# A change to a kernel

A Trainium2 kernel in Tile for eight cores. Each change is traced through the code before it is run; then its result is given, and at the end why.

## The inputs

From the reference program:

~~~python
D_MODEL = 1024
BATCH = 1
SEQ = 512
DEPTH = 1
N_GROUPS_A = 8
GROUP_DIM_A = 64
WIDTH_A = N_GROUPS_A * GROUP_DIM_A
CHUNK = 128
N_HEADS_B = 8
HEAD_DIM_B = 64
WIDTH_B = N_HEADS_B * HEAD_DIM_B
MOBA_BLOCK = 256
MOBA_TOPK = 3
Q_BLOCK = 64
ROPE_THETA = 10000.0
D_FF = 2816
CONV_WIDTH = 3
DEEPNORM_ALPHA = (2.0 * DEPTH) ** 0.25
DEEPNORM_BETA = (8.0 * DEPTH) ** -0.25
LN_EPS = 1e-5
PROJ_WIDTH = 2 * WIDTH_A + 3 * WIDTH_B + 2 * D_MODEL
kernel_name = "hybrid_sgu_moba_convffn_deepnorm"
_first_inputs = setup_float32
_narrow_inputs = setup_float32
~~~

## The kernel

This version passes the check below. Lines that stand in the diff are not repeated here, as marked.

~~~python
import numpy as np
import ml_dtypes
from concourse import mybir
import concourse.bass as bass
ALU = mybir.AluOpType
ACTF = mybir.ActivationFunctionType
AX = mybir.AxisListType
BF = mybir.dt.bfloat16
F32 = mybir.dt.float32
G8 = [list(range(8))]
CORES = ("core_a", "core_b", "hbm")
# ... lines 12 to 182 stand in the diff
            nc.vector.bn_aggr(out=mv[:, t, :], in_=stv[:, :, t, :])
        ve = T([128, 4], F32, "ve")
# ... lines 185 to 201 stand in the diff
        vn = T([128, 4, 64], BF, "vn")
        for t in range(4):
            nc.vector.tensor_scalar(out=vn[:, t, :], in0=vu[:, t, 0:64], scalar1=mv[:, t, 0:1], scalar2=rs[:, t:t + 1],
                                    op0=ALU.subtract, op1=ALU.mult)
        nc.vector.tensor_mul(out=vn[:], in0=vn[:], in1=gs[:].unsqueeze(1).to_broadcast([128, 4, 64]))
# ... lines 207 to 275 stand in the diff
            ps_p = PS([128, 2], F32, "ps_p" + nm)
            nc.tensor.matmul(ps_p[:], lhsT=pair[:], rhs=s2[:], start=True, stop=True)
            mu = T([128, 2], F32, "mu" + nm)
# ... lines 279 to 321 stand in the diff
            nc.vector.tensor_mul(out=hd[:].rearrange("p r t -> p (r t)"), in0=ga[0:m, :], in1=cc[1][0:m, :])
# ... lines 323 to 339 stand in the diff
~~~

## The check

Each version is built for the chip and then run in the instruction-level simulator with its race detector on. The run must end, and the outputs must be finite and agree with the reference within bounds. A version can fail by a data race, a semaphore race, a deadlock, NaN or inf, wrong values, a read of memory that it has not written, or a refusal by the build. The simulator fills memory that was never written with NaN and refuses most reads of bytes that still belong to an earlier tile. Tile gives a tile its slot at its first write; tiles of one tag take their slots in the order in which the code first writes them, while other ready work may be reordered; a deadlock over slots is found when the kernel is built. The race detector takes semaphore waits and drains, with what follows from them, as order. Queue order serves between TensorE's matmuls and transposes, except in the row-tile case below; on another engine it does not order a compute instruction's write after an earlier compute instruction's read, whatever the distance. It also counts as data races, when nothing orders them, two engines on one PSUM bank and 32-partition quadrant, reads included; two matmuls from different row tiles of one tiling mode into one bank and quadrant; and two Pool instructions in which different Q7 cores both read or both write the same 16 partitions, the cores being counted from each operand's start partition. A wait on an engine's compute instruction covers its earlier compute instructions. Most reads of SBUF or PSUM bytes last written under another tensor's name are refused, padding included.

## Change 1, to the kernel above

~~~diff
--- before.py
+++ after.py
@@ -12,171 +12,224 @@
 ALPHA = 2.0 ** 0.25
 EPS = 1e-5
 NEG = -1e30
+DEPTH_Q = 4
 def input_shard_spec():
     return {
-        "x": (None, CORES, None),
         "sgu_ln_g": (None, CORES),
         "sgu_ln_b": (None, CORES),
         "w_spatial": (None, CORES, None, None),
         "b_spatial": (None, CORES, None),
+        "b_gate": (None, CORES),
     }
 def _consts():
     half = 32
     inv = 10000.0 ** (-np.arange(half, dtype=np.float64) / half)
-    ang = np.arange(512, dtype=np.float64)[:, None] * inv[None, :]
-    d = np.arange(64)
-    cos = np.cos(ang)[:, d % 32].T
-    sin = np.sin(ang)[:, d % 32].T
-    cos = np.concatenate([cos, cos], 0)
-    sin = np.concatenate([sin, sin], 0)
+    ang = (np.arange(512, dtype=np.float64)[:, None] * inv[None, :]).reshape(4, 128, 32).transpose(1, 0, 2)
+    cos, sin = np.cos(ang), np.sin(ang)
     ident = np.eye(128)
     p = np.arange(128)
     maskq = np.where(p[None, :] > p[:, None], NEG, 0.0)
     maskt = maskq.T
     tril_t = (p[:, None] <= p[None, :]).astype(np.float64)
-    perm = np.zeros((128, 128))
-    for blk in (0, 64):
-        for i in range(32):
-            perm[blk + 32 + i, blk + i] = -1.0
-            perm[blk + i, blk + 32 + i] = 1.0
     pair = 0.5 * ((p[:, None] % 64) == (p[None, :] % 64))
-    c1 = np.concatenate([ident, perm, cos, sin], 1)
+    c1 = np.concatenate([ident, cos.reshape(128, 128), sin.reshape(128, 128)], 1)
     c2 = np.concatenate([maskq, maskt, tril_t, pair], 1)
-    return c1.astype(ml_dtypes.bfloat16), c2.astype(ml_dtypes.bfloat16)
+    ind = np.zeros((8, 4, 128))
+    for v in range(4):
+        for h in range(2):
+            ind[2 * v + h, v, h * 64:(h + 1) * 64] = 1.0
+    return [a.astype(ml_dtypes.bfloat16) for a in (c1, c2, ind.reshape(8, 512))]
 def kernel(tc, ins, outs):
     nc = tc.nc
     out = outs[0]
-    c1_np, c2_np = _consts()
+    c1_np, c2_np, ind_np = _consts()
     c1_d = nc.inline_tensor(c1_np, name="const_one")
     c2_d = nc.inline_tensor(c2_np, name="const_two")
-    pid = nc.sync.partition_id()
-    with tc.sbuf_pool(name="sb", bufs=1) as sb, tc.psum_pool(name="ps", bufs=8) as pp:
+    ind_d = nc.inline_tensor(ind_np, name="const_ind")
+    with tc.sbuf_pool(name="sb", bufs=1) as sb, tc.psum_pool(name="ps", bufs=1) as pp:
         def T(shape, dt, name):
             return sb.tile(shape, dt, name=name)
-        def PS(shape, dt, name):
-            return pp.tile(shape, dt, name=name, tag="ps")
-        xs = T([64, 1024], BF, "xs")
-        nc.sync.dma_start(out=xs[:], in_=ins["x"][0])
-        c1 = T([128, 1280], BF, "c1")
+        def PS(shape, dt, name, tag="mm"):
+            return pp.tile(shape, dt, name=name, tag=tag, bufs={"mm": 4, "tr": 2, "acc": 2}[tag])
+        xb = T([128, 4, 1024], BF, "xb")
+        xin = ins["x"][0].rearrange("(t p) n -> p t n", p=128)
+        nc.sync.dma_start(out=xb[:, 0, :], in_=xin[:, 0, :])
+        c1 = T([128, 384], BF, "c1")
         nc.scalar.dma_start(out=c1[:], in_=c1_d[:])
-        ident, perm = c1[:, 0:128], c1[:, 128:256]
-        cos, sin = c1[:, 256:768], c1[:, 768:1280]
+        ident = c1[:, 0:128]
+        cosv = c1[:, 128:256].rearrange("p (t f) -> p t f", t=4)
+        sinv = c1[:, 256:384].rearrange("p (t f) -> p t f", t=4)
+        pid = nc.sync.partition_id()
         win = ins["w_in"][0].rearrange("(k p) n -> p k n", p=128)
+        w_va = T([128, 8, 128], BF, "w_va")
+        nc.sync.dma_start(out=w_va[:, :, 0:64], in_=win[:, :, bass.ds(pid * 64 + 512, 64)])
+        nc.sync.dma_start(out=w_va[:, :, 64:128], in_=win[:, :, bass.ds(pid * 64, 64)])
+        for t in range(1, 4):
+            nc.sync.dma_start(out=xb[:, t, :], in_=xin[:, t, :])
         w_qk = T([128, 8, 128], BF, "w_qk")
         nc.sync.dma_start(out=w_qk[:, :, 0:64], in_=win[:, :, bass.ds(pid * 64 + 1024, 64)])
         nc.sync.dma_start(out=w_qk[:, :, 64:128], in_=win[:, :, bass.ds(pid * 64 + 1536, 64)])
-        w_uv = T([128, 8, 192], BF, "w_uv")
-        nc.sync.dma_start(out=w_uv[:, :, 0:64], in_=win[:, :, bass.ds(pid * 64 + 512, 64)])
-        nc.sync.dma_start(out=w_uv[:, :, 64:128], in_=win[:, :, bass.ds(pid * 64, 64)])
-        nc.sync.dma_start(out=w_uv[:, :, 128:192], in_=win[:, :, bass.ds(pid * 64 + 2048, 64)])
-        w_g = T([128, 8, 2, 128], BF, "w_g")
-        nc.sync.dma_start(out=w_g[:, :, 0, :], in_=win[:, :, bass.ds(pid * 128 + 2560, 128)])
-        nc.sync.dma_start(out=w_g[:, :, 1, :], in_=win[:, :, bass.ds(pid * 128 + 3584, 128)])
+        w_v = T([128, 8, 64], BF, "w_v")
+        nc.sync.dma_start(out=w_v[:], in_=win[:, :, bass.ds(pid * 64 + 2048, 64)])
+        fifo = []
+        def bulk(o, i):
+            d = nc.sync.dma_start(out=o, in_=i)
+            if len(fifo) >= DEPTH_Q:
+                tc.add_manual_dep(fifo[-DEPTH_Q].ins, d.ins.name,
+                                  mybir.DependencyInfo(mybir.DependencyClass.Sync, mybir.DependencyReason.DATA),
+                                  reason="queue depth")
+            fifo.append(d)
         c2 = T([128, 512], BF, "c2")
-        nc.scalar.dma_start(out=c2[:], in_=c2_d[:])
+        bulk(c2[:], c2_d[:])
         maskq, maskt, trilt, pair_b = (c2[:, i * 128:(i + 1) * 128] for i in range(4))
         wsp = T([128, 128], BF, "wsp")
-        nc.gpsimd.dma_start(out=wsp[:], in_=ins["w_spatial"][0, 0])
+        nc.scalar.dma_start(out=wsp[:], in_=ins["w_spatial"][0, 0])
+        gs = T([128, 64], BF, "gs")
+        nc.scalar.dma_start(out=gs[:], in_=ins["sgu_ln_g"][0:1, :].to_broadcast([128, 64]))
+        bs_ = T([128, 64], BF, "bs_")
+        nc.scalar.dma_start(out=bs_[:], in_=ins["sgu_ln_b"][0:1, :].to_broadcast([128, 64]))
         rows = T([16, 352], BF, "rows")
         nc.vector.memset(rows[:], 0.0)
-        gs = T([128, 64], BF, "gs")
-        nc.gpsimd.dma_start(out=gs[:], in_=ins["sgu_ln_g"][0:1, :].to_broadcast([128, 64]))
-        bs_ = T([128, 64], BF, "bs_")
-        nc.gpsimd.dma_start(out=bs_[:], in_=ins["sgu_ln_b"][0:1, :].to_broadcast([128, 64]))
-        nc.sync.dma_start(out=rows[8:9, 0:128], in_=ins["b_gate"][0:1, bass.ds(pid * 128, 128)])
-        nc.sync.dma_start(out=rows[9:10, 0:128], in_=ins["b_gate"][0:1, bass.ds(pid * 128 + 1024, 128)])
-        nc.gpsimd.dma_start(out=rows[10:11, 0:128], in_=ins["b_spatial"][0])
-        nc.sync.dma_start(out=rows[0:3, :], in_=ins["conv_w"][0, :, bass.ds(pid * 352, 352)])
-        nc.sync.dma_start(out=rows[3:6, :], in_=ins["conv_w"][0, :, bass.ds(pid * 352 + 2816, 352)])
-        nc.sync.dma_start(out=rows[6:7, :], in_=ins["conv_b"][0:1, bass.ds(pid * 352, 352)])
-        nc.sync.dma_start(out=rows[7:8, :], in_=ins["conv_b"][0:1, bass.ds(pid * 352 + 2816, 352)])
+        nc.scalar.dma_start(out=rows[8:10, 0:128], in_=ins["b_gate"][0].rearrange("(g n) -> g n", g=2))
+        nc.scalar.dma_start(out=rows[10:11, 0:128], in_=ins["b_spatial"][0])
+        w_g = T([128, 8, 256], BF, "w_g")
+        for k in range(0, 8, 4):
+            bulk(w_g[:, k:k + 4, :], win[:, k:k + 4, bass.ds(pid * 256 + 2560, 256)])
+        w_a = T([128, 4, 1024], BF, "w_a")
+        wav = ins["w_branch_a"][0].rearrange("(k p) n -> p k n", p=128)
+        w_b = T([128, 4, 1024], BF, "w_b")
+        wbv = ins["w_branch_b"][0].rearrange("(k p) n -> p k n", p=128)
+        for k in range(4):
+            bulk(w_a[:, k, :], wav[:, k, :])
+        for k in range(4):
+            bulk(w_b[:, k, :], wbv[:, k, :])
         xr = T([128, 512], BF, "xr")
         for h in range(2):
-            nc.gpsimd.dma_start(out=xr[h * 64:(h + 1) * 64, :], in_=ins["x"][0, :, h * 512:(h + 1) * 512])
-        lnp = {}
-        for nm in ("ln1_g", "ln1_b", "ln2_g", "ln2_b"):
-            t = T([128, 512], BF, nm)
-            for h in range(2):
-                nc.gpsimd.dma_start(out=t[h * 64:(h + 1) * 64, :], in_=ins[nm][0:1, h * 512:(h + 1) * 512].to_broadcast([64, 512]))
-            lnp[nm] = t
-        w_a = T([128, 4, 1024], BF, "w_a")
-        nc.sync.dma_start(out=w_a[:], in_=ins["w_branch_a"][0].rearrange("(k p) n -> p k n", p=128))
-        w_b = T([128, 4, 1024], BF, "w_b")
-        nc.sync.dma_start(out=w_b[:], in_=ins["w_branch_b"][0].rearrange("(k p) n -> p k n", p=128))
+            bulk(xr[h * 64:(h + 1) * 64, :], ins["x"][0, bass.ds(pid * 64, 64), h * 512:(h + 1) * 512])
         w_o = T([128, 8, 1024], BF, "w_o")
-        nc.sync.dma_start(out=w_o[:], in_=ins["w_out"][0].rearrange("(k p) n -> p k n", p=128))
+        wov = ins["w_out"][0].rearrange("(k p) n -> p k n", p=128)
+        for k in range(8):
+            bulk(w_o[:, k, :], wov[:, k, :])
+        for i, (o, nm) in enumerate(((0, "conv_w"), (3, "conv_w"), (6, "conv_b"), (7, "conv_b"))):
+            off = 0 if i in (0, 2) else 2816
+            src = ins["conv_w"][0] if i < 2 else ins["conv_b"]
+            n = 3 if i < 2 else 1
+            nc.sync.dma_start(out=rows[o:o + n, :], in_=src[0:n, bass.ds(pid * 352 + off, 352)])
+        ind = T([8, 512], BF, "ind")
+        nc.scalar.dma_start(out=ind[:], in_=ind_d[:])
+        lnr = T([8, 512], BF, "lnr")
+        for v, nm in enumerate(("ln1_g", "ln1_b", "ln2_g", "ln2_b")):
+            nc.scalar.dma_start(out=lnr[2 * v:2 * v + 2, :], in_=ins[nm][0].rearrange("(h n) -> h n", h=2))
         w_up = T([128, 8, 704], BF, "w_up")
         wupr = ins["w_up"][0].rearrange("(k p) n -> p k n", p=128)
-        nc.sync.dma_start(out=w_up[:, :, 0:352], in_=wupr[:, :, bass.ds(pid * 352, 352)])
-        nc.sync.dma_start(out=w_up[:, :, 352:704], in_=wupr[:, :, bass.ds(pid * 352 + 2816, 352)])
+        for k in range(0, 8, 4):
+            for g in range(2):
+                bulk(w_up[:, k:k + 4, g * 352:(g + 1) * 352], wupr[:, k:k + 4, bass.ds(pid * 352 + 2816 * g, 352)])
         wdr = ins["w_down"][0].rearrange("(r f) n -> f r n", r=8)
         CH = [(0, 128), (128, 128), (256, 96)]
         w_d = []
         for c, (o, m) in enumerate(CH):
             t = T([m, 8, 1024], BF, f"w_d{c}")
-            for r0 in range(0, 8, 2):
-                nc.sync.dma_start(out=t[:, r0:r0 + 2, :], in_=wdr[o:o + m, r0:r0 + 2, :])
+            for r0 in range(8):
+                bulk(t[:, r0:r0 + 1, :], wdr[o:o + m, r0:r0 + 1, :])
             w_d.append(t)
+        V = T([128, 4, 65], BF, "V")
+        nc.gpsimd.memset(V[:, :, 64:65], 1.0)
+        nhalf = T([128, 4], F32, "nhalf")
+        nc.gpsimd.memset(nhalf[:], -0.5)
+        qkT = T([128, 2, 512], BF, "qkT")
+        nc.gpsimd.memset(qkT[64:128, :, :], 0.0)
         ones = T([128, 128], BF, "ones")
         nc.gpsimd.memset(ones[:], 1.0)
-        nhalf = T([128, 4], F32, "nhalf")
-        nc.gpsimd.memset(nhalf[:], -0.5)
-        qT = T([128, 512], BF, "qT")
-        kT = T([128, 512], BF, "kT")
-        nc.gpsimd.memset(qT[64:128, :], 0.0)
-        nc.gpsimd.memset(kT[64:128, :], 0.0)
-        V = T([128, 4, 65], BF, "V")
-        nc.gpsimd.memset(V[:, :, 64:65], 1.0)
         def bcast(name, o, i, kind, pat):
             with tc.collective(replica_groups=G8, shared_outs=[o], sems=1, stream=name) as cc:
                 (recv,) = cc.sems
                 inc = cc.remote_dma_broadcast_einops(o, i, remote_sem=recv, **{kind: pat})
                 cc.wait_inc(recv, inc, acquire=[o])
-        ps_x = PS([128, 8, 64], BF, "ps_x")
-        for k in range(8):
-            nc.tensor.transpose(ps_x[:, k, :], xs[:, k * 128:(k + 1) * 128], ident[0:64, 0:64])
-        xsT = T([128, 512], BF, "xsT")
-        nc.vector.tensor_copy(out=xsT[:], in_=ps_x[:].rearrange("p k t -> p (k t)"))
-        xT = T([128, 8, 8, 64], BF, "xT")
-        bcast("agx", xT[:], xsT[:].rearrange("p (k t) -> p k t", k=8), "repeat", "R p k t -> S p k R t")
-        xTv = xT[:].rearrange("p k r t -> p k (r t)")
-        ps_qk = PS([128, 512], F32, "ps_qk")
-        for k in range(8):
-            nc.tensor.matmul(ps_qk[:], lhsT=w_qk[:, k, :], rhs=xTv[:, k, :], start=k == 0, stop=k == 7)
-        qk = T([128, 512], BF, "qk")
-        nc.scalar.copy(out=qk[:], in_=ps_qk[:])
-        ps_rot = PS([128, 512], F32, "ps_rot")
-        nc.tensor.matmul(ps_rot[:], lhsT=perm, rhs=qk[:], start=True, stop=True)
-        qc = T([128, 512], BF, "qc")
-        nc.vector.tensor_mul(out=qc[:], in0=qk[:], in1=cos)
-        qs = T([128, 512], BF, "qs")
-        nc.vector.tensor_mul(out=qs[:], in0=ps_rot[:], in1=sin)
-        nc.vector.tensor_add(out=kT[0:64, :], in0=qc[64:128, :], in1=qs[64:128, :])
-        nc.vector.tensor_add(out=qT[0:64, :], in0=qc[0:64, :], in1=qs[0:64, :])
+        xT = T([128, 8, 512], BF, "xT")
         vu = T([128, 4, 128], BF, "vu")
-        for t2 in range(2):
-            ps_uv = PS([128, 2, 256], F32, f"ps_uv{t2}")
-            for t in range(2):
-                tt = t2 * 2 + t
-                for k in range(8):
-                    nc.tensor.matmul(ps_uv[:, t, 0:192], lhsT=xTv[:, k, tt * 128:tt * 128 + 128], rhs=w_uv[:, k, :],
-                                     start=(k == 0), stop=(k == 7))
-            nc.vector.tensor_copy(out=V[:, 2 * t2:2 * t2 + 2, 0:64], in_=ps_uv[:, :, 128:192])
-            nc.scalar.activation(out=vu[:, 2 * t2:2 * t2 + 2, :], in_=ps_uv[:, :, 0:128], func=ACTF.Gelu)
-        cw = []
-        for c, (o, m) in enumerate(CH):
-            ps_c = PS([128, 16], BF, f"ps_c{c}")
-            nc.tensor.transpose(ps_c[0:m, :], rows[:, o:o + m], ident[0:16, 0:16])
-            t = T([128, 16], F32, f"cw{c}")
-            nc.vector.tensor_copy(out=t[0:m, :], in_=ps_c[0:m, :])
-            cw.append(t)
-        bgh = T([128, 2], F32, "bgh")
-        nc.vector.tensor_scalar(out=bgh[:], in0=cw[0][:, 8:10], scalar1=0.5, scalar2=None, op0=ALU.mult)
         st = T([128, 4, 6], F32, "st")
         for t in range(4):
+            tok = slice(t * 128, t * 128 + 128)
+            for kh in range(2):
+                ps_x = PS([128, 4, 128], BF, f"ps_x{t}{kh}", "tr")
+                for k in range(4):
+                    kk = kh * 4 + k
+                    nc.tensor.transpose(ps_x[:, k, :], xb[:, t, kk * 128:(kk + 1) * 128], ident)
+                if kh == 0:
+                    nc.vector.tensor_copy(out=xT[:, kh * 4:kh * 4 + 4, tok], in_=ps_x[:])
+                else:
+                    nc.scalar.copy(out=xT[:, kh * 4:kh * 4 + 4, tok], in_=ps_x[:])
+            ps_vu = PS([128, 128], F32, f"ps_vu{t}")
+            for k in range(8):
+                nc.tensor.matmul(ps_vu[:], lhsT=xT[:, k, tok], rhs=w_va[:, k, :], start=k == 0, stop=k == 7)
+            nc.scalar.activation(out=vu[:, t, :], in_=ps_vu[:], func=ACTF.Gelu)
             nc.vector.bn_stats(out=st[:, t, :], in_=vu[:, t, 0:64])
         st_all = T([128, 8, 24], F32, "st_all")
         bcast("agst", st_all[:], st[:].rearrange("p a b -> p (a b)"), "repeat", "R p f -> S p R f")
+        qkr = T([128, 4, 2, 64], BF, "qkr")
+        for t2 in range(2):
+            tt = slice(t2 * 2, t2 * 2 + 2)
+            ps_qk = PS([128, 2, 128], F32, f"ps_qk{t2}")
+            for t in range(2):
+                tok = slice((t2 * 2 + t) * 128, (t2 * 2 + t) * 128 + 128)
+                for k in range(8):
+                    nc.tensor.matmul(ps_qk[:, t, :], lhsT=xT[:, k, tok], rhs=w_qk[:, k, :], start=k == 0, stop=k == 7)
+            qv = ps_qk[:].rearrange("p t (a f) -> p t a f", f=32)
+            rc = T([128, 2, 4, 32], BF, f"rc{t2}")
+            rsn = T([128, 2, 4, 32], BF, f"rsn{t2}")
+            nc.vector.tensor_mul(out=rc[:], in0=qv, in1=cosv[:, tt, :].unsqueeze(2).to_broadcast([128, 2, 4, 32]))
+            nc.vector.tensor_mul(out=rsn[:], in0=qv, in1=sinv[:, tt, :].unsqueeze(2).to_broadcast([128, 2, 4, 32]))
+            rc5 = rc[:].rearrange("p t (q h) f -> p (t q) h f", h=2)
+            rs5 = rsn[:].rearrange("p t (q h) f -> p (t q) h f", h=2)
+            o5 = qkr[:, tt, :, :].rearrange("p t q (h f) -> p (t q) h f", h=2)
+            nc.vector.tensor_sub(out=o5[:, :, 0, :], in0=rc5[:, :, 0, :], in1=rs5[:, :, 1, :])
+            nc.vector.tensor_add(out=o5[:, :, 1, :], in0=rc5[:, :, 1, :], in1=rs5[:, :, 0, :])
+            ps_q = PS([64, 2, 256], BF, f"ps_q{t2}", "tr")
+            for q in range(2):
+                for t in range(2):
+                    nc.tensor.transpose(ps_q[:, q, t * 128:t * 128 + 128], qkr[:, t2 * 2 + t, q, :], ident)
+            nc.scalar.copy(out=qkT[0:64, :, t2 * 256:t2 * 256 + 256], in_=ps_q[:])
+        qT, kT = qkT[:, 0, :], qkT[:, 1, :]
+        negm = T([128, 4], F32, "negm")
+        dg = T([128, 4, 128], BF, "dg")
+        def scores(i):
+            n = 128 * (i + 1)
+            ps_s = PS([128, 512], F32, f"ps_s{i}")
+            nc.tensor.matmul(ps_s[:, 0:n], lhsT=qT[:, i * 128:i * 128 + 128], rhs=kT[:, 0:n], start=True, stop=False, skip_group_check=True)
+            nc.tensor.matmul(ps_s[:, n - 128:n], lhsT=ident, rhs=maskq, start=False, stop=True, skip_group_check=True)
+            nc.vector.tensor_reduce(out=negm[:, i:i + 1], in_=ps_s[:, 0:n], axis=AX.X, op=ALU.max, negate=True)
+            nc.vector.tensor_scalar(out=dg[:, i, :], in0=ident, scalar1=negm[:, i:i + 1], scalar2=None, op0=ALU.mult)
+        order = (3, 2, 1, 0)
+        for i in order:
+            scores(i)
+        ps_v = PS([128, 4, 64], F32, "ps_v")
+        for t in range(4):
+            for k in range(8):
+                nc.tensor.matmul(ps_v[:, t, :], lhsT=xT[:, k, t * 128:t * 128 + 128], rhs=w_v[:, k, :], start=k == 0, stop=k == 7)
+        nc.scalar.copy(out=V[:, :, 0:64], in_=ps_v[:])
+        ps_y = PS([128, 4, 65], F32, "ps_y", "acc")
+        for i in order:
+            ps_t = PS([128, 4, 128], F32, f"ps_t{i}")
+            for j in range(i + 1):
+                nc.tensor.matmul(ps_t[:, j, :], lhsT=kT[:, j * 128:j * 128 + 128], rhs=qT[:, i * 128:i * 128 + 128],
+                                 start=j == 0, stop=False, skip_group_check=True)
+            nc.tensor.matmul(ps_t[:, i, :], lhsT=ident, rhs=maskt, start=False, stop=False, skip_group_check=True)
+            for j in range(i + 1):
+                nc.tensor.matmul(ps_t[:, j, :], lhsT=ones[:], rhs=dg[:, i, :], start=False, stop=j == i, skip_group_check=True)
+            pt = T([128, i + 1, 128], BF, f"pt{i}")
+            nc.scalar.activation(out=pt[:], in_=ps_t[:, 0:i + 1, :], func=ACTF.Exp, scale=0.125)
+            for j in range(i + 1):
+                nc.tensor.matmul(ps_y[:, i, :], lhsT=pt[:, j, :], rhs=V[:, j, :],
+                                 start=(j == 0 and i == order[0]), stop=(j == i), skip_group_check=True)
+        rinv = T([128, 4, 1], F32, "rinv")
+        nc.vector.reciprocal(out=rinv[:], in_=ps_y[:, :, 64:65])
+        yb = T([64, 4, 2, 64], BF, "yb")
+        for h in range(2):
+            hp = slice(h * 64, h * 64 + 64)
+            nc.vector.tensor_mul(out=yb[:, :, h, :], in0=ps_y[hp, :, 0:64], in1=rinv[hp].to_broadcast([64, 4, 64]))
+        yb_all = T([64, 8, 64], BF, "yb_all")
+        bcast("a2ayb", yb_all[:], yb[:].rearrange("p a b d -> p (a b) d"), "rearrange", "R p S f -> S p R f")
         mv = T([128, 4, 2], F32, "mv")
         stv = st_all[:].rearrange("p r (a b) -> p r a b", b=6)
         for t in range(4):
@@ -185,17 +238,7 @@
         nc.vector.tensor_scalar(out=ve[:], in0=mv[:, :, 1], scalar1=EPS, scalar2=None, op0=ALU.add)
         rs = T([128, 4], F32, "rs")
         nc.gpsimd.tensor_tensor(out=rs[:], in0=ve[:], in1=nhalf[:], op=ALU.pow)
-        gsend = T([128, 8, 2, 64], BF, "gsend")
-        for g in range(2):
-            ps_g = PS([128, 512], F32, f"ps_g{g}")
-            for k in range(8):
-                nc.tensor.matmul(ps_g[:], lhsT=w_g[:, k, g, :], rhs=xTv[:, k, :], start=k == 0, stop=k == 7)
-            nc.scalar.activation(out=gsend[:, :, g, :], in_=ps_g[:].rearrange("p (r t) -> p r t", r=8),
-                                 func=ACTF.Tanh, bias=bgh[:, g:g + 1], scale=0.5)
-        gall = T([128, 8, 2, 64], BF, "gall")
-        bcast("a2ag", gall[:].rearrange("p r a t -> p r (a t)"), gsend[:].rearrange("p r a t -> p r (a t)"),
-              "rearrange", "R p S f -> S p R f")
-        ps_w = PS([128, 128], BF, "ps_w")
+        ps_w = PS([128, 128], BF, "ps_w", "tr")
         nc.tensor.transpose(ps_w[:], wsp[:], ident)
         WT = T([128, 128], BF, "WT")
         nc.vector.tensor_mul(out=WT[:], in0=ps_w[:], in1=trilt)
@@ -207,69 +250,67 @@
         nc.vector.tensor_add(out=vn[:], in0=vn[:], in1=bs_[:].unsqueeze(1).to_broadcast([128, 4, 64]))
         ps_m = PS([128, 4, 64], F32, "ps_m")
         nc.tensor.matmul(ps_m[:], lhsT=WT[:], rhs=vn[:], start=True, stop=True)
+        cw = []
+        for c, (o, m) in enumerate(CH):
+            ps_c = PS([128, 16], BF, f"ps_c{c}", "tr")
+            nc.tensor.transpose(ps_c[0:m, :], rows[:, o:o + m], ident[0:16, 0:16])
+            t = T([128, 16], F32, f"cw{c}")
+            if c == 0:
+                bgh = T([128, 3], F32, "bgh")
+                nc.vector.tensor_copy(out=bgh[:], in_=ps_c[0:m, 8:11])
+                nc.vector.tensor_scalar(out=bgh[:, 0:2], in0=bgh[:, 0:2], scalar1=0.5, scalar2=None, op0=ALU.mult)
+            nc.vector.tensor_copy(out=t[0:m, 0:8], in_=ps_c[0:m, 0:8])
+            for s in (slice(3, 6), slice(7, 8)):
+                nc.vector.tensor_scalar(out=t[0:m, s], in0=t[0:m, s], scalar1=1.0 / ALPHA, scalar2=None, op0=ALU.mult)
+            cw.append(t)
         ya = T([64, 4, 2, 64], BF, "ya")
         for h in range(2):
             hp = slice(h * 64, h * 64 + 64)
-            nc.vector.scalar_tensor_tensor(out=ya[:, :, h, :], in0=ps_m[hp], scalar=cw[0][hp, 10:11], in1=vu[hp, :, 64:128],
+            nc.vector.scalar_tensor_tensor(out=ya[:, :, h, :], in0=ps_m[hp], scalar=bgh[hp, 2:3], in1=vu[hp, :, 64:128],
                                            op0=ALU.add, op1=ALU.mult)
         ya_all = T([64, 8, 64], BF, "ya_all")
         bcast("a2aya", ya_all[:], ya[:].rearrange("p a b d -> p (a b) d"), "rearrange", "R p S f -> S p R f")
-        negm = T([128, 4], F32, "negm")
-        dg = T([128, 512], BF, "dg")
-        for i in range(4):
-            n = 128 * (i + 1)
-            ps_s = PS([128, 512], F32, f"ps_s{i}")
-            nc.tensor.matmul(ps_s[:, 0:n], lhsT=qT[:, i * 128:i * 128 + 128], rhs=kT[:, 0:n], start=True, stop=False, skip_group_check=True)
-            nc.tensor.matmul(ps_s[:, n - 128:n], lhsT=ident, rhs=maskq, start=False, stop=True, skip_group_check=True)
-            nc.vector.tensor_reduce(out=negm[:, i:i + 1], in_=ps_s[:, 0:n], axis=AX.X, op=ALU.max, negate=True)
-            nc.vector.tensor_scalar(out=dg[:, i * 128:i * 128 + 128], in0=ident, scalar1=negm[:, i:i + 1], scalar2=None, op0=ALU.mult)
-        ps_y = PS([128, 4, 65], F32, "ps_y")
-        for j in range(4):
-            n = 512 - 128 * j
-            ps_t = PS([128, 512], F32, f"ps_t{j}")
-            nc.tensor.matmul(ps_t[:, 0:n], lhsT=kT[:, j * 128:j * 128 + 128], rhs=qT[:, j * 128:512], start=True, stop=False, skip_group_check=True)
-            nc.tensor.matmul(ps_t[:, 0:128], lhsT=ident, rhs=maskt, start=False, stop=False, skip_group_check=True)
-            nc.tensor.matmul(ps_t[:, 0:n], lhsT=ones[:], rhs=dg[:, j * 128:512], start=False, stop=True, skip_group_check=True)
-            pt = T([128, n], BF, f"pt{j}")
-            nc.scalar.activation(out=pt[:], in_=ps_t[:, 0:n], func=ACTF.Exp, scale=0.125)
-            for i in range(j, 4):
-                nc.tensor.matmul(ps_y[:, i, :], lhsT=pt[:, (i - j) * 128:(i - j) * 128 + 128], rhs=V[:, j, :],
-                                 start=(j == 0 and i == 0), stop=(j == i), skip_group_check=True)
-        rinv = T([128, 4, 1], F32, "rinv")
-        nc.vector.reciprocal(out=rinv[:], in_=ps_y[:, :, 64:65])
-        yb = T([64, 4, 2, 64], BF, "yb")
-        for h in range(2):
-            hp = slice(h * 64, h * 64 + 64)
-            nc.vector.tensor_mul(out=yb[:, :, h, :], in0=ps_y[hp, :, 0:64], in1=rinv[hp].to_broadcast([64, 4, 64]))
-        yb_all = T([64, 8, 64], BF, "yb_all")
-        bcast("a2ayb", yb_all[:], yb[:].rearrange("p a b d -> p (a b) d"), "rearrange", "R p S f -> S p R f")
+        gsend = T([128, 8, 2, 64], BF, "gsend")
+        for g in range(2):
+            ps_g = PS([128, 512], F32, f"ps_g{g}")
+            for k in range(8):
+                nc.tensor.matmul(ps_g[:], lhsT=w_g[:, k, g * 128:(g + 1) * 128], rhs=xT[:, k, :], start=k == 0, stop=k == 7)
+            nc.scalar.activation(out=gsend[:, :, g, :], in_=ps_g[:].rearrange("p (r t) -> p r t", r=8),
+                                 func=ACTF.Tanh, bias=bgh[:, g:g + 1], scale=0.5)
+        gall = T([128, 8, 2, 64], BF, "gall")
+        bcast("a2ag", gall[:].rearrange("p r a t -> p r (a t)"), gsend[:].rearrange("p r a t -> p r (a t)"),
+              "rearrange", "R p S f -> S p R f")
+        ga8 = gall[:].rearrange("p (b r) a t -> p b (r a) t", b=2)
         mm = []
         for nm, y_all, w in (("a", ya_all, w_a), ("b", yb_all, w_b)):
-            ps_yt = PS([128, 4, 64], BF, f"ps_yt{nm}")
+            ps_yt = PS([128, 4, 64], BF, f"ps_yt{nm}", "tr")
             yv = y_all[:].rearrange("p (c e) d -> p c (e d)", c=4)
             for c in range(4):
                 nc.tensor.transpose(ps_yt[:, c, :], yv[:, c, :], ident[0:64, 0:64])
             yT = T([128, 4, 64], BF, f"yT{nm}")
-            nc.vector.tensor_copy(out=yT[:], in_=ps_yt[:])
+            nc.vector.tensor_scalar(out=yT[:], in0=ps_yt[:], scalar1=0.5 / ALPHA, scalar2=None, op0=ALU.mult)
             ps_br = PS([128, 8, 64], F32, f"ps_br{nm}")
             for j in range(8):
                 for c in range(4):
                     nc.tensor.matmul(ps_br[:, j, :], lhsT=w[:, c, j * 128:j * 128 + 128], rhs=yT[:, c, :], start=c == 0, stop=c == 3)
             m = T([128, 8, 64], BF, f"m{nm}")
             gi = 0 if nm == "a" else 1
-            nc.vector.scalar_tensor_tensor(out=m[:], in0=gall[:, :, gi, :], scalar=1.0, in1=ps_br[:], op0=ALU.add, op1=ALU.mult)
+            nc.vector.scalar_tensor_tensor(out=m[:], in0=ga8[:, gi], scalar=1.0, in1=ps_br[:], op0=ALU.add, op1=ALU.mult)
             mm.append(m)
         mg = T([128, 8, 64], BF, "mg")
         nc.vector.tensor_add(out=mg[:], in0=mm[0][:], in1=mm[1][:])
         pair = T([128, 128], F32, "pair")
-        nc.vector.tensor_copy(out=pair[:], in_=pair_b)
-        xa = T([128, 512], F32, "xa")
-        nc.gpsimd.tensor_scalar(out=xa[:], in0=xr[:], scalar1=ALPHA, scalar2=None, op0=ALU.mult)
-        def layer_norm(ps, scale, res, g, b, o, nm):
-            r = T([128, 512], F32, "r" + nm)
-            nc.vector.scalar_tensor_tensor(out=r[:], in0=ps, scalar=scale, in1=res, op0=ALU.mult, op1=ALU.add)
+        nc.gpsimd.tensor_copy(out=pair[:], in_=pair_b)
+        lnp = []
+        for v in range(4):
+            ps_l = PS([128, 512], F32, f"ps_l{v}")
+            nc.tensor.matmul(ps_l[:], lhsT=ind[:, v * 128:(v + 1) * 128], rhs=lnr[:], start=True, stop=True)
+            t = T([128, 512], BF, f"lnp{v}")
+            nc.scalar.copy(out=t[:], in_=ps_l[:])
+            lnp.append(t)
+        def layer_norm(ps, g, b, o, nm):
             s6 = T([128, 6], F32, "s6" + nm)
-            nc.vector.bn_stats(out=s6[:], in_=r[:])
+            nc.vector.bn_stats(out=s6[:], in_=ps)
             s2 = T([128, 2], F32, "s2" + nm)
             nc.vector.bn_aggr(out=s2[:], in_=s6[:])
             nc.vector.scalar_tensor_tensor(out=s2[:, 1:2], in0=s2[:, 0:1], scalar=s2[:, 0:1], in1=s2[:, 1:2], op0=ALU.mult, op1=ALU.add)
@@ -279,43 +320,55 @@
             nc.vector.tensor_copy(out=mu[:], in_=ps_p[:])
             var = T([128, 1], F32, "var" + nm)
             nc.vector.scalar_tensor_tensor(out=var[:], in0=mu[:, 0:1], scalar=mu[:, 0:1], in1=mu[:, 1:2], op0=ALU.mult, op1=ALU.subtract)
-            nc.vector.tensor_scalar(out=var[:], in0=var[:], scalar1=-1.0, scalar2=EPS, op0=ALU.mult, op1=ALU.add)
+            nc.vector.tensor_scalar(out=var[:], in0=var[:], scalar1=-1.0, scalar2=EPS / ALPHA ** 2, op0=ALU.mult, op1=ALU.add)
             rstd = T([128, 1], F32, "rstd" + nm)
             nc.gpsimd.tensor_tensor(out=rstd[:], in0=var[:], in1=nhalf[:, 0:1], op=ALU.pow)
             t = T([128, 512], F32, "t" + nm)
-            nc.vector.scalar_tensor_tensor(out=t[:], in0=r[:], scalar=mu[:, 0:1], in1=g[:], op0=ALU.subtract, op1=ALU.mult)
-            nc.vector.scalar_tensor_tensor(out=o, in0=t[:], scalar=rstd[:], in1=b[:], op0=ALU.mult, op1=ALU.add)
-        ps_mix = PS([128, 512], F32, "ps_mix")
+            nc.vector.scalar_tensor_tensor(out=t[:], in0=ps, scalar=mu[:, 0:1], in1=g[:], op0=ALU.subtract, op1=ALU.mult)
+            for h in range(2):
+                s = slice(h * 256, h * 256 + 256)
+                nc.vector.scalar_tensor_tensor(out=o[h][:], in0=t[:, s], scalar=rstd[:], in1=b[:, s], op0=ALU.mult, op1=ALU.add)
+        ps_mix = PS([128, 512], F32, "ps_mix", "acc")
+        nc.tensor.matmul(ps_mix[:], lhsT=ident, rhs=xr[:], start=True, stop=False, skip_group_check=True)
         for k in range(8):
             for h in range(2):
                 nc.tensor.matmul(ps_mix[h * 64:(h + 1) * 64, :], lhsT=mg[:, k, :], rhs=w_o[:, k, h * 512:(h + 1) * 512],
-                                 start=k == 0, stop=k == 7)
-        x1 = T([128, 512], BF, "x1")
-        layer_norm(ps_mix[:], 0.5, xa[:], lnp["ln1_g"], lnp["ln1_b"], x1[:], "l1")
-        ps_xt = PS([128, 4, 2, 64], BF, "ps_xt")
-        for jj in range(4):
-            nc.tensor.transpose(ps_xt[:, jj, :, :].rearrange("p h t -> p (h t)"), x1[:, jj * 128:(jj + 1) * 128], ident)
-        x1s = T([128, 4, 2, 64], BF, "x1s")
-        nc.vector.tensor_copy(out=x1s[:], in_=ps_xt[:])
-        x1T = T([128, 8, 512], BF, "x1T")
-        bcast("agx1", x1T[:], x1s[:].rearrange("p j h t -> p (j h t)"), "repeat", "R p f -> S p R f")
-        x1Tv = x1T[:].rearrange("p r (j h t) -> p r j h t", j=4, h=2)
-        xa1 = T([128, 512], F32, "xa1")
-        nc.gpsimd.tensor_scalar(out=xa1[:], in0=x1[:], scalar1=ALPHA, scalar2=None, op0=ALU.mult)
+                                 start=False, stop=k == 7, skip_group_check=True)
+        x1 = [T([128, 256], BF, f"x1{h}") for h in range(2)]
+        layer_norm(ps_mix[:], lnp[0], lnp[1], x1, "l1")
+        x1Tv = []
+        for h in range(2):
+            ps_xt = PS([128, 2, 128], BF, f"ps_xt{h}", "tr")
+            for jj in range(2):
+                nc.tensor.transpose(ps_xt[:, jj, :], x1[h][:, jj * 128:(jj + 1) * 128], ident)
+            x1s = T([128, 256], BF, f"x1s{h}")
+            nc.vector.tensor_copy(out=x1s[:], in_=ps_xt[:].rearrange("p j t -> p (j t)"))
+            x1T = T([128, 8, 256], BF, f"x1T{h}")
+            bcast(f"agx1{h}", x1T[:], x1s[:], "repeat", "R p f -> S p R f")
+            x1Tv.append(x1T[:].rearrange("p r (j h t) -> p r j h t", j=2, h=2))
+        ps_f = PS([128, 512], F32, "ps_f", "acc")
+        for h in range(2):
+            nc.tensor.matmul(ps_f[:, h * 256:(h + 1) * 256], lhsT=ident, rhs=x1[h][:], start=h == 0, stop=False, skip_group_check=True)
         hid_all = []
         for c, (o, m) in enumerate(CH):
             cc = []
             for g in range(2):
                 ps_h = PS([128, 512], F32, f"ps_h{c}{g}")
-                for k in range(8):
-                    nc.tensor.matmul(ps_h[0:m, :], lhsT=w_up[:, k, g * 352 + o:g * 352 + o + m], rhs=x1Tv[:, :, k % 4, k // 4, :],
-                                     start=k == 0, stop=k == 7)
+                for n, (a, j, h) in enumerate((a, j, h) for a in range(2) for j in range(2) for h in range(2)):
+                    k = h * 4 + a * 2 + j
+                    nc.tensor.matmul(ps_h[0:m, :], lhsT=w_up[:, k, g * 352 + o:g * 352 + o + m], rhs=x1Tv[a][:, :, j, h, :],
+                                     start=n == 0, stop=n == 7)
                 ct = T([128, 512], F32, f"ct{c}{g}")
                 w3 = [cw[c][0:m, 3 * g + i:3 * g + i + 1] for i in range(3)]
                 nc.scalar.activation(out=ct[0:m, :], in_=ps_h[0:m, :], func=ACTF.Identity, bias=cw[c][0:m, 6 + g:7 + g], scale=w3[2])
                 nc.vector.scalar_tensor_tensor(out=ct[0:m, 1:512], in0=ps_h[0:m, 0:511], scalar=w3[1], in1=ct[0:m, 1:512], op0=ALU.mult, op1=ALU.add)
-                nc.vector.scalar_tensor_tensor(out=ct[0:m, 2:512], in0=ps_h[0:m, 0:510], scalar=w3[0], in1=ct[0:m, 2:512], op0=ALU.mult, op1=ALU.add)
-                cc.append(ct)
+                if g == 0:
+                    fin = ct
+                else:
+                    fin = T([128, 512], BF, f"cg{c}")
+                    nc.gpsimd.tensor_copy(out=fin[0:m, 0:2], in_=ct[0:m, 0:2])
+                nc.vector.scalar_tensor_tensor(out=fin[0:m, 2:512], in0=ps_h[0:m, 0:510], scalar=w3[0], in1=ct[0:m, 2:512], op0=ALU.mult, op1=ALU.add)
+                cc.append(fin)
             ga = T([128, 512], BF, f"ga{c}")
             nc.scalar.activation(out=ga[0:m, :], in_=cc[0][0:m, :], func=ACTF.Gelu)
             hd = T([m, 8, 64], BF, f"hd{c}")
@@ -323,17 +376,17 @@
             ha = T([m, 8, 64], BF, f"ha{c}")
             bcast(f"a2ah{c}", ha[:], hd[:], "rearrange", "R p S f -> S p R f")
             hid_all.append(ha)
-        ps_f = PS([128, 512], F32, "ps_f")
         for c in range(3):
             for r in range(8):
                 for h in range(2):
                     nc.tensor.matmul(ps_f[h * 64:(h + 1) * 64, :], lhsT=hid_all[c][:, r, :], rhs=w_d[c][:, r, h * 512:(h + 1) * 512],
-                                     start=(c == 0 and r == 0), stop=(c == 2 and r == 7))
-        yo = T([128, 512], BF, "yo")
-        layer_norm(ps_f[:], 1.0, xa1[:], lnp["ln2_g"], lnp["ln2_b"], yo[:], "l2")
-        y_all = T([128, 8, 512], BF, "y_all")
-        bcast("agy", y_all[:], yo[:], "repeat", "R p f -> S p R f")
+                                     start=False, stop=(c == 2 and r == 7), skip_group_check=True)
+        yo = [T([128, 256], BF, f"yo{h}") for h in range(2)]
+        layer_norm(ps_f[:], lnp[2], lnp[3], yo, "l2")
         ov = out[0].rearrange("(r t) n -> t r n", r=8)
-        for h in range(2):
-            eng = nc.sync if h == 0 else nc.scalar
-            eng.dma_start(out=ov[:, :, h * 512:(h + 1) * 512], in_=y_all[h * 64:(h + 1) * 64])
+        for q in range(2):
+            y_all = T([128, 8, 256], BF, f"y_all{q}")
+            bcast(f"agy{q}", y_all[:], yo[q][:], "repeat", "R p f -> S p R f")
+            for h in range(2):
+                eng = nc.sync if h == 0 else nc.scalar
+                eng.dma_start(out=ov[:, :, h * 512 + q * 256:h * 512 + q * 256 + 256], in_=y_all[h * 64:(h + 1) * 64])
~~~

### Trace

1. The hunks in order.
- Spec and constants: `x` loses its shard and `b_gate` gains one; cos/sin become token-major; `perm` goes and `ind` (8 by 512) comes.
- Pools: the single PSUM tag of 8 becomes `mm` 4, `tr` 2, `acc` 2.
- Loads: `xb` takes all of x; `bulk` adds a manual edge four DMAs back; many loads move from the Pool queue to scalar or sync; `w_g` is 256 contiguous columns per core; `lnr` holds LN rows.
- Front: `agx` is gone. `xT`, `vu`, `st`, `qkr`, `qkT`, `V` and attention are rebuilt, and attention moves before the SGU.
- Middle: `bgh` takes three columns, half of `cw` is scaled by 1/ALPHA, gates move later, `ga8` views `gall`.
- Tail: residuals enter through identity matmuls in `ps_mix` and `ps_f`; x1 and yo split into column halves; `agx1` and `agy` become two broadcasts each; `cg` is bf16, with a Pool copy of two columns.

2. Sharding and gates. Is the right bias with the right column? Core c holds b_gate[256c:256c+256]. `rearrange("(g n) -> g n", g=2)` puts halves in rows 8 and 9, matching `w_g` columns `pid * 256 + 2560` split at `g * 128`. The last core ends at 2560+2048=4608, the projection width. After `a2ag`, gall[p,S,a,t] is gate column 256S+128a+p. `"p (b r) a t -> p b (r a) t"` gives b=S//4 and index 2r+a. For S=5, a=1: b=1, j=3, feature 384+p of gate b, as `ps_br[:, j, :]` needs. r has stride 128 and a stride 64, so they merge. This agrees.

3. Loads. `xr` takes `bass.ds(pid * 64, 64)` on sync, where pid lives. No scalar load uses pid. Could a load moved off the Pool queue now need a cast, which the Trainium skill's DMA page allows only on SWDGE? The dtypes of the LN and spatial inputs are not printed; x itself was loaded both by sync and by Pool into BF tiles, so nothing printed shows a cast. The rows loop: i=0 row 0 offset 0; i=1 row 3 offset 2816; i=2 row 6 offset 0; i=3 row 7 offset 2816. Rows 11–15 hold the memset zeros. All eight `lnr` rows and all of `ind` are written.

4. `bulk`. Call 5 waits for call 1, call 6 for call 2, and the last for the fourth before it. Every edge points backwards in code on the sync queue, and no awaited DMA depends on a later one. Its source data are inputs or constants, so no wait cycle forms.

5. PSUM slots. 4+2+2=8 banks; the largest tile is 2 KiB. `tr`: `ps_x00` and `ps_x01` take two slots, and `ps_x10` waits for the vector copy. `acc`: `ps_y`, `ps_mix`, then `ps_f` after `ps_y` is read by `rinv` and `yb`. Those reads precede x1 in dataflow, so `ps_f` is not stuck. `mm`: `ps_s3` is freed by its reduce, `ps_t3` by Exp, the `ps_l` tiles by scalar copies, `ps_p` by `mu`. Each release depends only on earlier code, so no slot cycle appears.

6. Front values. `xT[:, kh * 4:kh * 4 + 4, tok]` is complete for t before `ps_vu{t}`, and its two copies read different banks. `ps_qk[:, 1, :]` starts after group 0 has stopped; its start clears bits, not data. RoPE: a = q-low, q-high, k-low, k-high. Output low = low·cos − high·sin and high = high·cos + low·sin, the sense of the removed `perm`. In `cosv`, token t·128+p sits at [p,t], as `reshape(4, 128, 32).transpose(1, 0, 2)` gives. The (t q) merges have strides 128 and 64 and hold. Each multiply has one PSUM input.

7. `qkT`. Rows 0–63 come from `ps_q`, rows 64–127 from the Pool memset, so the K=128 score matmul reads no unwritten row. Does that memset race another Pool memset? Its output starts at partition 64, so core 0 serves partitions 64–79, while core 4 serves those in `V`, `nhalf` and `ones`. Bytes differ between the tiles. The old sequence, which passed, also had half memsets between full ones, and every other new Pool operand starts at partition 0. The suspicion is weak and stays as a small residue.

8. Attention. For i=3, `ps_t` j=0 starts and clears the bank; j=1..3 find clear bits and overwrite; the mask adds to block 3; then `ones`·`dg[:, 3, :]` adds negm per query to all four. For i=0 only block 0 is used, and Exp reads `0:i + 1`. In `ps_y`, does an i=2 group meet stale bits? The sole start is i=3, j=0, first in code; the Trainium skill's PSUM page says a first_mm clears the whole bank over the written quadrants and later groups on disjoint columns overwrite. Tile keeps TensorE accesses to one tensor's bank in queue order. This closes.

9. Scales. `yT` carries 0.5/ALPHA, so `ps_mix` = x + mix/ALPHA; LN with EPS/ALPHA² equals LN of ALPHA·x + mix with EPS. For the FFN the g=1 taps 3:6 and bias 7 carry 1/ALPHA, the linear factor of `hd`, while the Gelu half is untouched. `bgh` scales columns 0:2 only; column 2 stays the spatial bias.

10. Identity seeds. `ps_mix` is started over 128 partitions and 512 columns by `ident`·`xr`, so all four quadrants' bits are set. The later M=64 matmuls accumulate into halves with the same K=128 row tile. `ps_f`: h=0 starts and clears the bank, h=1 overwrites columns 256:512, and the `w_d` matmuls add. The layouts match: partition h·64+t holds columns of half h.

11. x1 split. x1[a] transposed at jj yields feature h·512+a·256+jj·128+p, and `k = h * 4 + a * 2 + j` is that block. First trip (0,0,0) uses k=0, the second (h=1) k=4, the last k=7. The output slice `h * 512 + q * 256` inverts the same map for `yo`.

12. Late tiles. `lnp`: ind[2v+h, v, h·64..] selects `lnr` row 2v+h, giving g or b per half. `cg`: Pool writes 0:2 from `ct` after the vector add, and vector writes 2:512, so `hd` reads only written bytes. `layer_norm` reads `ps` in PSUM with SBUF `g`: one PSUM tensor input, legal. `cw` column 8 and beyond is unwritten, but reads stop at `6 + g` = 7.

13. Space, in bytes per partition. Loads and constants through `w_d` come to about 114,600; front and attention about 24,000; the middle about 15,500; the tail about 48,000. The total is about 202,000 against about 212,800, more than 5 KiB clear.

14. Collectives. `agst`, `a2ayb`, `a2aya`, `a2ag`, two `agx1`, three `a2ah` and two `agy` run in one order on every core, each with its own stream and landing tile. No landing tile shares a tag, so a peer's write meets no older tile.

15. Weighing. No fault was found. The riskiest new access is the seeded accumulation in `ps_f` with a single start, closed by `start=h == 0` on the first matmul in that bank and `start=False` afterwards. Residual doubts are the Pool half memset, the cast question and the builder's handling of the manual edges. The forecast is a pass.

Verdict before the run: it passes the check (chance of passing: 80 in 100).

### Result

The version deadlocked.

~~~text
concourse.bass_interp.DeadlockException: Deadlock detected!
Tile ps_v_387 (needed by I-388, InstMatmult from kernel.py::209) is waiting for a slot of tag 'mm' of pool 'ps' (bufs=4); all of that tag's slots are held by ps_s0_382, ps_s1_377, ps_s2_372, ps_s3_367.
If the tiles on a line above must be live at the same time, raise bufs= for their tag or give some of them another tag.
Core 0, ins I-118, InstDMACopy from kernel.py::76 deadlocked waiting for instruction I-135, InstDMACopy from kernel.py::76 to complete in instruction I-118
Core 0, ins I-130, InstDMACopy from kernel.py::76 deadlocked waiting for instruction I-136, InstDMACopy from kernel.py::76 to complete in instruction I-130
Core 0, ins I-139, InstDMACopy from kernel.py::76 deadlocked waiting for instruction I-144, InstDMACopy from kernels/tile_
~~~

## Trying a fix

The message, cut in its last line, gives DMAs of line 76, the `dma_start` in `bulk`: I-118 waits for the later I-135, I-130 for I-136, I-139 for I-144. These numbers fit bulk calls 1, 2 and 9 waiting for calls 5, 6 and 13. So the first argument of `add_manual_dep` is the instruction that waits, and `tc.add_manual_dep(fifo[-DEPTH_Q].ins, d.ins.name,` makes each old DMA wait for a new one; step 4 read the edge the other way. Call 1 loads `c2`, which holds `maskq`. Without it no mask matmul or reduce of `ps_s3` to `ps_s0` runs, all four `mm` slots stay held and `ps_v` gets none. A repair that keeps the queue depth must make `d` wait for the DMA four calls back. Raising `bufs` would leave `c2` unloaded. No other call of `add_manual_dep` is printed.

~~~diff
--- before.py
+++ after.py
@@ -76,5 +76,5 @@
             d = nc.sync.dma_start(out=o, in_=i)
             if len(fifo) >= DEPTH_Q:
-                tc.add_manual_dep(fifo[-DEPTH_Q].ins, d.ins.name,
+                tc.add_manual_dep(d.ins, fifo[-DEPTH_Q].ins.name,
                                   mybir.DependencyInfo(mybir.DependencyClass.Sync, mybir.DependencyReason.DATA),
                                   reason="queue depth")
~~~

Every manual edge now makes a later bulk DMA wait for one already issued, so `c2` lands, the four reduces free their `mm` slots and `ps_v` gets one. The count of four DMAs, the PSUM banks and the SBUF total stay as they were. The remaining risk is a fault that the deadlock hid: the seeded sums in `ps_mix` and `ps_f`, the Pool memset from partition 64, or the split broadcasts. None was found, so a pass is more likely than not. Chance of passing: 82 in 100.

The patched version passed the check.

The pass confirms that turning the edge clears the deadlock, and that no second fault the check looks for was hidden; the patched version was not run on a chip. The patch cures the fault for the check. It gives up no part of the change: `DEPTH_Q` and all the `bulk` loads stay. The run does not show that the queue depth is needed. The code shows no second place to mend.

## Why change 1 failed

In `tc.add_manual_dep` the instruction given first waits for the one named second; the waits in the message show this, and the pass agrees. The 49 `bulk` calls chain the first load, through every fourth call, to the last `w_d` load. The edges alone form no cycle; likely the place in the sync order closes it. Before the change no manual edge held these loads.

On a chip. The build stops while the instructions are being ordered, so no program exists and nothing reaches a chip.

The trace in hindsight. Step 4 went wrong. "Call 5 waits for call 1" and "Every edge points backwards in code" were stated without support, and step 1 had already read the edge as "four DMAs back". The call was never matched to what its first argument means, and both readings needed following.

Step 5 inherited the error: "Each release depends only on earlier code" fails once `c2` waits for later loads. Step 15 listed the manual edges as a doubt but did not pursue it. The patched version passed with the rest of the change as it was.

Step 13 miscounts: the listed loads and constants through `w_d` total 116,672 bytes per partition, not about 114,600. The difference is about 2 KiB and did not cause this result. Its figure for front and attention is too high by about as much: those tiles come to 21,656 bytes before padding, not about 24,000, so the total of about 202,000 still holds.

To carry over. When a change adds `tc.add_manual_dep`, establish which argument waits, then follow the edges in that direction against the order of the issuing queue. A slot complaint may only be the tail of a load that never starts, so trace what the slot holders' readers need.
